# A change to a kernel

A Trainium2 kernel in raw Bass. Each change is traced through the code before it is run; then its result is given, and at the end why.

## The inputs

From the reference program:

~~~python
D_MODEL = 1024
BATCH = 1
SEQ = 512
DEPTH = 1
DEC_BATCH = 8
DEC_SEQ = 16
PAST_LEN = 256
CHUNK = 64
Q_BLOCK = 128
ROPE_THETA = 10000.0
EPS = 1e-6
RET_HEADS = 4
RET_DK = D_MODEL // RET_HEADS
RET_DV = 2 * RET_DK
RET_W_QK = RET_HEADS * RET_DK
RET_W_V = RET_HEADS * RET_DV
DIFF_HEADS = 8
DIFF_DH = D_MODEL // (2 * DIFF_HEADS)
DIFF_DV = 2 * DIFF_DH
DIFF_W_QK = DIFF_HEADS * 2 * DIFF_DH
DIFF_W_V = DIFF_HEADS * DIFF_DV
N_BRANCHES = 2
IN_COLS = 2 * RET_W_QK + 2 * RET_W_V + 2 * DIFF_W_QK + DIFF_W_V + N_BRANCHES * D_MODEL
N_GROUPS = 4
EXPERTS_PER_GROUP = 4
N_EXPERTS = N_GROUPS * EXPERTS_PER_GROUP
TOP_K = 2
D_EXPERT = 512
kernel_name = 'hybrid_retention_diffattn_hmoe_stream_step'
~~~

The reference program's inputs, by name, type and shape:

~~~text
x_prompt: float32 [1, 512, 1024]
x_sample: float32 [8, 16, 1024]
c_prompt: float32 [1, 1024]
c_sample: float32 [8, 1024]
cache_diff_k: float32 [1, 8, 256, 8, 128]
cache_diff_v: float32 [1, 8, 256, 8, 128]
state_ret: float32 [1, 8, 4, 256, 512]
w_ada: float32 [1, 1024, 6144]
b_ada: float32 [1, 6144]
norm1_g: float32 [1, 1024]
w_in: float32 [1, 1024, 11264]
diff_qnorm_g: float32 [1, 64]
diff_knorm_g: float32 [1, 64]
diff_lambda_q1: float32 [1, 64]
diff_lambda_k1: float32 [1, 64]
diff_lambda_q2: float32 [1, 64]
diff_lambda_k2: float32 [1, 64]
diff_subln_g: float32 [1, 128]
w_br_ret: float32 [1, 2048, 1024]
w_br_diff: float32 [1, 1024, 1024]
w_out: float32 [1, 1024, 1024]
norm2_g: float32 [1, 1024]
w_group: float32 [1, 1024, 4]
b_group: float32 [1, 4]
w_expert_router: float32 [1, 1024, 16]
b_expert: float32 [1, 16]
w1: float32 [1, 16, 1024, 512]
w3: float32 [1, 16, 1024, 512]
w2: float32 [1, 16, 512, 1024]
~~~

## The kernel

This version passes the check below. Parts that the changes do not touch are left out, as marked.

~~~python
import math
from contextlib import ExitStack
from typing import NamedTuple
import numpy as np
import concourse.bass as bass
from concourse import mybir
F32 = mybir.dt.float32
F32R = mybir.dt.float32r
I32 = mybir.dt.int32
BF16 = mybir.dt.bfloat16
ALU = mybir.AluOpType
ACT = mybir.ActivationFunctionType
AX = mybir.AxisListType.X
# ... lines 14 to 22 left out
NP_T = SEQ // P
KT = D_MODEL // P
RH, RDK, RDV = 4, 256, 512
DH, DDH, DDV = 8, 64, 128
# ... lines 27 to 33 left out
W = 512
# ... lines 35 to 48 left out
class Links:
    def __init__(self, eng, sem, base=0):
        self.eng, self.sem, self.base, self.n = eng, sem, base, 0
    def __call__(self, ins):
        self.n += 1
        ins.then_inc(self.sem, 1)
# ... lines 55 to 96 left out
        before = [0] * NT
# ... lines 98 to 105 left out
def retention_order():
# ... lines 107 to 112 left out
    for h in range(RH + 1):
# ... lines 114 to 127 left out
        ad, sp = unit()
        jobs += ad + sp + [("T", h, t) for t in ROPE_ORDER]
        pieces += [f"V{h}", f"G{h}"]
        banks += [(f"V{h}", five), (f"G{h}", five), (f"AV{h}", four)]
# ... lines 132 to 138 left out
def phase_r(nc, io, K):
# ... lines 140 to 146 left out
    with ExitStack() as ctx:
        sem = lambda name: K.semaphore("r_" + name)
        many = lambda name, n: [sem(f"{name}{i}") for i in range(n)]
        raw, lo, hi = K.ring
        S = nc.alloc_sbuf_tensor_at("r_S", [P, 8, RDV], F32, offset=K.wts_at + 32768)
# ... lines 152 to 166 left out
        v4_hi = sb("r_v4_hi", [P, RDV], F32R, at=at_oT + 12288)
        v4_lo = sb("r_v4_lo", [P, RDV], F32R, at=at_oT + 14336)
# ... lines 169 to 194 left out
        pj = K.pj
# ... lines 196 to 205 left out
        pj_done, pj_free = sem("pj_done"), many("pj_free", NT)
# ... lines 207 to 211 left out
        v4_split, vk_out, vk_in = map(sem, ("v4_split", "vk_out", "vk_in"))
# ... lines 213 to 239 left out
        def bank_done(eng, name, t):
            eng.wait_ge(pj_done, o.done[name, t])
        def bank_taken(eng, name, t):
            eng.wait_ge(pj_free[t], o.turn[name, t] + 1)
# ... lines 244 to 254 left out
        def _(sp):
# ... lines 256 to 260 left out
            def load_piece(name, p):
# ... lines 262 to 270 left out
                else:
                    c0 = {"V": COL_RV + h * RDV, "G": COL_RG + h * RDV, "GR": COL_GATE + h * W, "DQ": COL_DQ, "DK": COL_DK}[name[:-1]]
# ... lines 273 to 280 left out
                    job_taken(sp, "SP", u - 2)
                sp.dma_start(mod[P - 1:P, u % 2], io["b_ada"][:, unit_cols(u)]).then_inc(ub_in[u % 2], 16)
                c = unit_cols(u).start % D_MODEL
                sp.dma_start(g2[0:9, u % 2], io["norm2_g"][:, c:c + UW].broadcast_to([9, UW])).then_inc(ub_in[u % 2], 16)
            def send_unit(u):
                job_taken(sp, "SP", u)
                seg, c = unit_cols(u).start // D_MODEL, unit_cols(u).start % D_MODEL
                sp.dma_start(io["mods"][0, seg - 2, 0:9, c:c + UW], spr[0:9, u % 2]).then_inc(m_out[u % 2], 16)
            def load_S(h, q):
                n = h * 2 + q // 2
                if n:
                    sp.wait_ge(S_out[q % 2], 64 * n)
                for j in range(4):
                    d, b = stream(4 * q + j)
                    sp.dma_start(S[:, q % 2 * 4 + j], io["state_ret"][0, b, h, d * P:(d + 1) * P, :]).then_inc(S_in[q % 2], 16)
            def store_S(h, q):
                for j in (2, 3):
                    job_taken(sp, "U", h, 4 * q + j)
                for j in range(4):
                    d, b = stream(4 * q + j)
                    sp.dma_start(io["o_state_s"][0, b, h, d * P:(d + 1) * P, :], S[:, q % 2 * 4 + j]).then_inc(S_out[q % 2], 16)
            def store_Sp(h):
                for d in range(2):
                    job_taken(sp, "S", h, d)
                    sp.dma_start(io["o_state_p"][0, 0, h, d * P:(d + 1) * P, :], S_p[:, d]).then_inc(Sp_out, 16)
            vk_home = io["yg"][0:4 * P].rearrange("(u q l) c -> q u l c", q=4, l=DEC_L)
            def send_k(h):
                sp.wait_ge(z_done, 5 * h + 5)
                if h:
                    sp.wait_ge(vk_in, 128 * h)
# ... lines 311 to 318 stand in the diff
                    s = u // 4
                    sp.dma_start(vk[64 * s:64 * s + 64, u % 4].bitcast(F32), io["yg"][64 * u:64 * u + 64, 0:RDV + RDK]).then_inc(vk_in, 16)
            def load_tab(h):
                if h:
                    sp.wait_ge(kd_done, h * NP_T)
                    sp.wait_ge(z_done, h * 5)
                    job_taken(sp, "C", h - 1, 2)
                    job_taken(sp, "C", h - 1, 3)
                sp.dma_start(tab[:], io["tab_ret"][h]).then_inc(tab_in, 16)
            sp.dma_start(c10[0:1], io["c_prompt"]).then_inc(s_c, 16)
            sp.dma_start(c10[1:9], io["c_sample"]).then_inc(s_c, 16)
            sp.dma_start(c10[9:10], io["norm1_g"]).then_inc(s_ident, 16)
            sp.dma_start(K.ident[:], io["ident"]).then_inc(s_ident, 16)
            for t in range(NP_T):
                sp.dma_start(x[:, t], io["x_prompt"][0, t * P:(t + 1) * P, :]).then_inc(x_in[t], 16)
            sp.dma_start(x[:, NP_T], io["x_sample"].rearrange("b l d -> (b l) d")).then_inc(x_in[NP_T], 16)
            load_ada(0)
            sp.dma_start(sel[:], io["sel"][:, 2 * P:2 * P + 16]).then_inc(s_sel, 16)
            sp.wait_ge(mod_zero, 1)
            sp.dma_start(modA[P - 1:P], io["b_ada"][:, 0:4 * W]).then_inc(s_bias, 16)
            load_ada(1)
            for p in range(2):
                load_piece("QK0", p)
            load_ada(2)
            load_ada(3)
            for p in (2, 3):
                load_piece("QK0", p)
            sp.dma_start(rope[:], io["rope_ret"]).then_inc(rope_in, 16)
            sp.dma_start(K.g16[:], io["g16"]).then_inc(rope_in, 16)
            load_tab(0)
            u = 0
            for i, name in enumerate(weights[1:]):
                was, h = weights[i], int(weights[i][-1])
                if was[0] == "G" and was[1] != "R":
                    spread_vk(h)
                for p in range(4 if name != "DK0" else 3):
                    load_piece(name, p)
                    if was[0] == "V":
# ... lines 357 to 396 left out
                    elif was[0] == "G" and was[1] != "R":
# ... lines 398 to 410 left out
        def _(pool):
            def split_lo(name, p):
                pool.wait_ge(hi_done, o.piece[name, p] + 1)
                pool.tensor_tensor(lo[:, p], raw[:, p], hi[:, p].bitcast(F32), ALU.subtract).then_inc(lo_done, 1)
            pool.memset(modA[96:P], 0.0).then_inc(mod_zero, 1)
            pool.wait_ge(mod_zero, 1)
            pool.memset(mod[96:P], 0.0).then_inc(mod_zero, 1)
            pool.wait_ge(mod_zero, 2)
            for name in weights:
                h = int(name[-1])
                for p in range(4 if name != "DK0" else 3):
                    split_lo(name, p)
                    if name[0] == "G" and name[1] != "R" and p == 0:
                        if h == 0:
                            pool.memset(qz[:], 0.0).then_inc(qz_set, 1)
                            pool.wait_ge(qz_set, 1)
                        pool.wait_ge(tab_in, 16 * h + 16)
                        job_taken(pool, "T", h, NP_T)
                        for d in range(2):
                            diag = qz[:, d].rearrange("p b c -> p (b c)")
                            diag = bass.AP(tensor=diag.tensor, offset=diag.offset, ap=[list(diag.ap[0]), [2 * 32, 4], [32 + DEC_L, 2], [1, DEC_L]])
                            pool.tensor_tensor(diag, qkT[:, d, SEQ:].rearrange("p (j e l) -> p j e l", e=2, l=DEC_L),
                                               tab[:, T_QDEC:T_QDEC + P].rearrange("p (j e l) -> p j e l", e=2, l=DEC_L),
                                               ALU.mult).then_inc(z_done, 1)
                        row, by = qk[:, NP_T, 1], tab[:, T_KROW:T_KROW + 1]
                        if h:
                            pool.wait_ge(vk_out, 128 * h)
                        pool.tensor_scalar(k4_lo[:].bitcast(F32), row, by, None, ALU.mult).then_inc(z_done, 1)
                        pool.wait_ge(z_done, 5 * h + 3)
                        pool.tensor_copy(k4_hi[:], k4_lo[:].bitcast(F32)).then_inc(z_done, 1)
# ... lines 441 to 448 stand in the diff
                                .then_inc(kd_done, 1)
        @block.scalar
        def _(act):
            act.wait_ge(s_c, 32)
            act.activation(c10[0:9], c10[0:9], ACT.Silu).then_inc(silu_done, 1)
            act.wait_ge(cT_done, 1)
            act.wait_ge(zeroed, 1)
            cT = pj[4][:, 0:10 * KT].rearrange("p (k c) -> p k c", c=10)
            act.activation(cS[:, :, 0:9], cT[:, :, 0:9], ACT.Copy).then_inc(cT_taken, 1)
            act.activation(gT[:].unsqueeze(2), cT[:, :, 9:10], ACT.Copy).then_inc(cT_taken, 1)
            for t in range(NT):
                act.wait_ge(x_in[t], 16)
                if t:
                    act.wait_ge(sumsq_x, t)
                act.activation(sq[:], x[:, t], ACT.Square, accum_out=st[:, 0, t:t + 1]).then_inc(sumsq_x, 1)
            act.wait_ge(var_x, 1)
            act.activation(st[:, 2, 0:NT], st[:, 1, 0:NT], ACT.Sqrt).then_inc(std_x, 1)
            act.wait_ge(rstd_x, 1)
            for t in range(3):
                act.activation(x[:, t], x[:, t], ACT.Copy, scale=st[:, 3, t:t + 1]).then_inc(xn_done, 1)
            def take_xT(q):
                act.wait_ge(xT_done, q + 1)
                act.activation(xT[quarter(q)], pj[q % 4][:].rearrange("p (k c) -> p k c", c=P), ACT.Copy).then_inc(xT_a, 1)
            def take_mod(i):
                act.wait_ge(mod_done, i + 1)
                if i == 0:
                    act.wait_ge(mod_zero, 1)
                act.activation(modA[0:105, BEGIN[i] * W:(BEGIN[i] + 1) * W], sm[i % 2][0:105], ACT.Copy).then_inc(mod_copied, 1)
            def hi_h(k):
                act.wait_ge(h_done, k + 1)
                act.activation(K.hT_hi[:, k], xT[:, k], ACT.Copy).then_inc(h_hi, 1)
            def split_hi(name, p):
                act.wait_ge(loaded[p], loads[name, p])
                act.activation(hi[:, p], raw[:, p], ACT.Copy).then_inc(hi_done, 1)
            def take(name, dst, func, done=None):
                for t in range(NT):
                    bank_done(act, name, t)
                    act.activation(dst(t), pj[t][:], func).then_inc(pj_free[t], 1)
            def take_unit(u):
                job_done(act, "AD", u)
                act.wait_ge(ub_in[u % 2], 32 * (u // 2 + 1))
                act.activation(mod[0:105, u % 2], job_bank("AD", u)[0:105, 0:UW], ACT.Copy).then_inc(job_free("AD", u), 1)
            def squares(h, t):
                bank, base = (X, RH * 0) if t == NP_T else (pj[t], 0)
                if t == NP_T:
                    act.wait_ge(x_done, h + 1)
                else:
                    bank_done(act, f"AV{h}", t)
# ... lines 497 to 499 left out
            def take_state(h, d):
# ... lines 501 to 503 left out
                act.activation(S_p[:, d], job_bank("S", h, d)[:], ACT.Copy).then_inc(job_free("S", h, d), 1)
            def take_oT(h, t):
                job_done(act, "O", h, t)
                act.activation(oT_hi[:, :, t * P:(t + 1) * P], job_bank("O", h, t)[:].rearrange("p (k c) -> p k c", c=P),
                               ACT.Copy).then_inc(oT_hi_done, 1)
# ... lines 509 to 525 left out
            for h in range(RH + 1):
# ... lines 527 to 535 left out
                    act.activation(st[:, 2, 0:NT], st[:, 1, 0:NT], ACT.Sqrt).then_inc(std_done, 1)
                    split_hi(b, 1)
                    take_oT(h - 1, 2)
                    take_oT(h - 1, 3)
                    split_hi(b, 2)
                    take_oT(h - 1, 4)
                if h < RH:
                    follow = f"BR{h - 1}" if h else "V0"
                    if h == 0:
                        for p in range(3):
                            split_hi("V0", p)
                    take(first, lambda t: qk[:, t].rearrange("p a c -> p (a c)"), ACT.Copy)
                    split_hi(follow, 3)
                else:
                    take(first, lambda t: qk[:, t].rearrange("p a c -> p (a c)"), ACT.Sigmoid)
                    split_hi(f"BR{h - 1}", 3)
                if h:
                    follow = f"V{h}" if h < RH else "GR1"
                    take_unit(u + 1)
                    split_hi(follow, 0)
                    split_hi(follow, 1)
                    take_unit(u + 2)
                    split_hi(follow, 2)
                    split_hi(follow, 3)
                    u += 3
                if h == RH:
                    break
                take_unit(u)
                u += 1
                for p in range(3):
# ... lines 566 to 577 stand in the diff
                    split_hi(follow, p)
                take(f"G{h}", lambda t: gate[:, t], ACT.Silu)
                squares(h, 0)
                squares(h, 1)
                split_hi(follow, 3)
                squares(h, 2)
                squares(h, 3)
                for d in range(2):
                    take_state(h, d)
            for p in range(3):
                split_hi("DQ0", p)
            take("GR1", lambda t: v[:, t], ACT.Sigmoid)
            split_hi("DQ0", 3)
            for p in range(3):
                split_hi("DK0", p)
        @block.vector
        def _(dve):
            links = Links(dve, link)
            dve.memset(cS[:], 0.0).then_inc(zeroed, 1)
            dve.wait_ge(sumsq_x, NT)
            dve.tensor_scalar(st[:, 1, 0:NT], st[:, 0, 0:NT], 1.0 / D_MODEL, EPS, ALU.mult, ALU.add).then_inc(var_x, 1)
            dve.wait_ge(std_x, 1)
            rsqrt_steps(dve, links, st[:, 3, 0:NT], st[:, 1, 0:NT], st[:, 2, 0:NT], st[:, 4, 0:NT])
            dve.sem_inc(rstd_x, 1)
            for t in (3, 4):
                dve.tensor_scalar(x[:, t], x[:, t], st[:, 3, t:t + 1], None, ALU.mult).then_inc(xT_d, 1)
            for q in range(1, 2 * NT, 2):
                dve.wait_ge(xT_done, q + 1)
                dve.tensor_copy(xT[quarter(q)], pj[q % 4][:].rearrange("p (k c) -> p k c", c=P)).then_inc(xT_d, 1)
            def modulate(half):
# ... lines 608 to 620 left out
                def lo_h(k):
                    dve.wait_ge(h_hi, k + 1)
                    dve.tensor_tensor(K.hT_lo[:, k], xT[:, k], K.hT_hi[:, k].bitcast(F32), ALU.subtract).then_inc(h_lo, 1)
# ... lines 624 to 627 left out
                    dve.tensor_scalar(xT[:, k, 0:SEQ], xT[:, k, 0:SEQ], scl[:, k, 0:1], shf[:, k, 0:1], ALU.mult, ALU.add)
                    links.sync()
                    dve.tensor_tensor(tail, part, both(shf, k), ALU.add).then_inc(h_done, 1)
                    if k % 4:
                        lo_h(k - 1)
                lo_h(4 * half + 3)
            modulate(0)
            modulate(1)
            def rotate(h, t):
                bank_taken(dve, f"QK{h}", t)
                a = qk[:, t].rearrange("p a (e c) -> p (a e) c", e=2)
                cos = bc(rope[:, t, 0].unsqueeze(1), [P, 4, P])
                sin = bc(rope[:, t, 1].unsqueeze(1), [P, 4, P])
                t1 = tmp[:, 0].rearrange("p (a e c) -> p a e c", a=2, e=2)
                t2 = tmp[:, 1].rearrange("p (a e c) -> p a e c", a=2, e=2)
                ae = qk[:, t].rearrange("p a (e c) -> p a e c", e=2)
                n = h * NT + ROPE_ORDER.index(t)
                if n:
                    dve.wait_ge(roped, n)
                links(dve.tensor_tensor(tmp[:, 0].rearrange("p (a c) -> p a c", a=4), a, cos, ALU.mult))
                links(dve.tensor_tensor(tmp[:, 1].rearrange("p (a c) -> p a c", a=4), a, sin, ALU.mult))
                links.sync()
                dve.tensor_tensor(ae[:, :, 0], t1[:, :, 0], t2[:, :, 1], ALU.subtract)
                dve.tensor_tensor(ae[:, :, 1], t1[:, :, 1], t2[:, :, 0], ALU.add).then_inc(roped, 1)
            def take_T(h, t):
                job_done(dve, "T", h, t)
                dve.tensor_copy(qkT[:, :, t * P:(t + 1) * P], job_bank("T", h, t)[:].rearrange("p (k c) -> p k c", c=P)) \
                   .then_inc(job_free("T", h, t), 1)
            def decay(h, j):
                n, c0 = (scoff[j + 1] - scoff[j], T_DEC) if j < NP_T else (P, T_SMP)
                job_done(dve, "C", h, j)
# ... lines 659 to 664 stand in the diff
                   .then_inc(job_free("U", h, u), 1)
            def gated_o(h, t):
                dve.wait_ge(sumsq, h * NT + t + 1)
                if t < NP_T:
                    bank_taken(dve, f"G{h}", t)
                    dve.tensor_tensor(gate[:, t], pj[t][:], gate[:, t], ALU.mult).then_inc(pj_free[t], 1)
                else:
                    dve.tensor_tensor(gate[:, t], X[:], gate[:, t], ALU.mult).then_inc(x_free, 1)
            def lo_oT(h, t):
                dve.wait_ge(oT_hi_done, h * NT + t + 1)
                s = (slice(None), slice(None), slice(t * P, (t + 1) * P))
                dve.tensor_tensor(oT_lo[s], job_bank("O", h, t)[:].rearrange("p (k c) -> p k c", c=P),
                                  oT_hi[s].bitcast(F32), ALU.subtract).then_inc(job_free("O", h, t), 1)
            def take_spread(u):
                job_done(dve, "SP", u)
                if u >= 2:
                    dve.wait_ge(m_out[u % 2], 16 * (u // 2))
                src, dst = job_bank("SP", u)[0:9, 0:UW], spr[0:9, u % 2]
                if unit_cols(u).start // D_MODEL == 4:
                    ins = dve.scalar_tensor_tensor(dst, src, 1.0, g2[0:9, u % 2], ALU.add, ALU.mult)
                else:
                    ins = dve.tensor_copy(dst, src)
                ins.then_inc(job_free("SP", u), 1)
            def add_branch(h, j, t):
                bank_done(dve, f"BR{h}" + "ab"[j], t)
                a = K.acc_ret[:, t, j * W:(j + 1) * W]
                if h == 0:
                    ins = dve.tensor_scalar(a, pj[t][:], st[:, 3, t:t + 1], None, ALU.mult)
                else:
                    ins = dve.scalar_tensor_tensor(a, pj[t][:], st[:, 3, t:t + 1], a, ALU.mult, ALU.add)
                ins.then_inc(pj_free[t], 1)
            dve.wait_ge(rope_in, 32)
            u = 0
            for h in range(RH + 1):
# ... lines 699 to 711 left out
                        rotate(h, 0)
                        rotate(h, 4)
                        rotate(h, 1)
                        take_spread(u + 1)
                    else:
                        take_spread(u + 1)
                    for t in range(NT):
                        add_branch(g, 0, t)
                    if h < RH:
                        rotate(h, 2)
                        rotate(h, 3)
                    for t in range(NT):
                        add_branch(g, 1, t)
                    take_spread(u + 2)
                    u += 3
                if h == RH:
                    break
                if h == 0:
                    rotate(h, 0)
                    rotate(h, 4)
                    take_spread(u)
                    rotate(h, 1)
                    take_T(h, 0)
                    rotate(h, 2)
                    take_T(h, 4)
                    rotate(h, 3)
                    for t in (1, 2, 3):
                        take_T(h, t)
                else:
                    take_spread(u)
# ... lines 742 to 747 stand in the diff
                    update(h, i)
                for t in range(NP_T):
                    gated_o(h, t)
            for j, name in enumerate(("GR0", "GR1")):
                src = (qk[:].rearrange("p t a c -> p t (a c)"), v)[j]
                for t in range(NT):
                    bank_taken(dve, name, t)
                    bank_taken(dve, f"BR{RH - 1}" + "ab"[j], t)
                    a = K.acc_ret[:, t, j * W:(j + 1) * W]
                    dve.tensor_tensor(a, a, src[:, t], ALU.mult).then_inc(fin, 1)
        @block.tensor
        def _(pe):
            pe.wait_ge(s_ident, 32)
            pe.wait_ge(silu_done, 1)
            for k in range(KT):
                last = pe.transpose(pj[4][:, 10 * k:10 * k + 10], c10[:, k * P:(k + 1) * P], K.ident[0:10, 0:10])
            last.then_inc(cT_done, 1)
            pe.wait_ge(cT_taken, 2)
            def stay_busy(n):
                for i in range(n):
                    pe.matmul(pj[4][:, 0:P], K.ident[:], K.ident[:], start=True, stop=True)
            stay_busy(36)
            def ada(i):
                pe.wait_ge(a_in[i], 32)
                if i >= 2:
                    pe.wait_ge(mod_copied, i - 1)
                for k in range(KT):
                    j = k % NH
                    last = pe.matmul(sm[i % 2][32 * j:32 * j + 32], cS[:, k], ada_raw[i][:, k], start=(k < NH), stop=(k >= KT - NH))
                last.then_inc(mod_done, 1)
# ... lines 778 to 788 left out
            def turn_x(q):
# ... lines 790 to 793 left out
                    pe.wait_ge(xn_done, t + 1)
                if q >= 4:
                    if q % 2:
                        pe.wait_ge(xT_d, (q - 4) // 2 + 1 + 2)
                    else:
                        pe.wait_ge(xT_a, (q - 4) // 2 + 1)
                for a in range(4):
                    k = 4 * (q // NT) + a
                    last = pe.transpose(pj[q % 4][:, a * P:(a + 1) * P], x[:, t, k * P:(k + 1) * P], K.ident[:])
                last.then_inc(xT_done, 1)
            def small(*job):
                n = o.job[job]
                if n >= 2:
                    pe.wait_ge(sm_free[n % 2], n // 2)
                return sm[n % 2]
            def project(name, stat_hi, stat_lo, between):
                parts = [("", range(KT))] if name[:2] != "BR" else [("a", range(4)), ("b", range(4))]
                for part, ks in parts:
                    for k in ks:
                        i = k + (4 if part == "b" else 0)
                        p, kk = i // 2, i % 2
                        between(i)
                        if kk == 0:
                            pe.wait_ge(lo_done, o.piece[name, p] + 1)
                        if name == "QK0":
                            pe.wait_ge(h_lo, k + 1)
                        for t in range(NT):
                            if k == 0:
                                turn = o.turn[name + part, t]
                                if turn:
                                    pe.wait_ge(pj_free[t], turn)
                                if part:
                                    job_taken(pe, "O", int(name[-1]), t)
                            s = slice(t * P, (t + 1) * P)
                            last = mm3(pe, pj[t][:], stat_hi[:, k, s], stat_lo[:, k, s], hi[:, p, kk], lo[:, p, kk],
                                       k == 0, k == ks[-1])
                            if k == ks[-1]:
                                last.then_inc(pj_done, 1)
                        if kk and k != ks[-1]:
                            last.then_inc(used, 1)
            def unit(u):
                out = small("AD", u)
                pe.wait_ge(u_in, 16 * (u + 1))
                for k in range(KT):
                    j = k % NH
                    last = pe.matmul(out[32 * j:32 * j + 32, 0:UW], cS[:, k], uraw[:, k], start=(k < NH), stop=(k >= KT - NH))
                last.then_inc(sm_done, 1)
            def spread(u):
                job_taken(pe, "AD", u)
                out = small("SP", u)
                pe.matmul(out[0:9, 0:UW], sel[:, 0:9], mod[:, u % 2], start=True, stop=True).then_inc(sm_done, 1)
            def turn_qk(h, t):
                pe.wait_ge(roped, h * NT + ROPE_ORDER.index(t) + 1)
                out = small("T", h, t)
                for a in range(4):
                    last = pe.transpose(out[:, a * P:(a + 1) * P], qk[:, t, a // 2, (a % 2) * P:(a % 2 + 1) * P], K.ident[:])
                last.then_inc(sm_done, 1)
            def scores(h, j):
                for t in range(j, NP_T) if j < NP_T else (NP_T,):
                    job_taken(pe, "T", h, t)
                out = small("C", h, j)
                ke = slice(j * P, (j + 1) * P)
                qs = slice(j * P, SEQ) if j < NP_T else ke
                w = qs.stop - qs.start
                for d in range(2):
                    last = pe.matmul(out[:, 0:w], qkT[:, 2 + d, ke], qkT[:, d, qs], start=(d == 0), stop=(d == 1))
                last.then_inc(sm_done, 1)
            def values(h, i):
                name = f"AV{h}"
                if o.turn[name, i]:
                    pe.wait_ge(pj_free[i], o.turn[name, i])
                for j in range(i + 1):
                    bank_taken(pe, f"V{h}", j)
                    job_taken(pe, "C", h, j)
                    c = scoff[j] + (i - j) * P
                    last = pe.matmul(pj[i][:], scT[:, c:c + P], v[:, j], start=(j == 0), stop=(j == i))
                last.then_inc(pj_done, 1)
            def sample_values(h):
                if h:
                    pe.wait_ge(x_free, h)
                bank_taken(pe, f"V{h}", NP_T)
# ... lines 875 to 898 left out
            def turn_o(h, t):
                if t < NP_T:
                    bank_taken(pe, f"AV{h}", t)
# ... lines 902 to 983 left out
            for h in range(RH + 1):
# ... lines 985 to 992 left out
                project(f"V{h}", *hT, lambda i: in_v(h, u, i))
                u += 1
                project(f"G{h}", *hT, lambda i: in_gate(h, i))
# ... lines 996 to 1017 left out
        self.bank = (((0, 1, 2, 0, 1), (2, 0, 1, 2, 0)), ((1,) * NT, (0, 1, 2, 0, 1)))[i]
# ... lines 1019 to 1030 left out
    def stream(self, h, after, every=4, count=DEC_B):
# ... lines 1032 to 1050 left out
class Jobs:
    def __init__(self, halves):
        self.number, self.bank, self.turn = {}, {}, {}
# ... lines 1054 to 1057 left out
        for h in range(STEPS * len(DIFF_GROUPS)):
            for at in halves:
# ... lines 1060 to 1065 left out
                if some(at.s_valued(h)):
                    add(1, "V", i, at.s_valued(h))
# ... lines 1068 to 1087 left out
class Experts:
    def __init__(self, nc, io, K, ctx, banks):
        self.io, self.K = io, K
        sem = lambda name: K.semaphore("m_" + name)
# ... lines 1092 to 1143 left out
        self.U, self.V, self.Y, self.T, self.AT, self.X = banks[0], banks[1], banks[2:4], banks[4:6], banks[6], banks[7]
# ... lines 1145 to 1196 left out
    def spread_banks(self, t):
        return (self.U, self.V) if t in (0, 4) else (self.T[0], self.T[1]) if t == 1 else (self.AT, self.X) if t == 2 else (self.Y[0], self.Y[1])
# ... lines 1199 to 1208 left out
    def run_sp(self, sp):
        io = self.io
        R = self.rounds(sp)
        with sp.Fori(0, R) as r:
# ... lines 1213 to 1233 left out
    def run_pool(self, pool):
        R = self.rounds(pool)
# ... lines 1236 to 1238 left out
        with pool.Fori(0, R) as r:
# ... lines 1240 to 1269 left out
    def run_act(self, act):
        R = self.rounds(act)
        with act.Fori(0, R) as r:
            def high_part(n):
# ... lines 1274 to 1278 left out
                act.activation(self.hi[self.slot(n)][:], self.raw[self.slot(n)][:], ACT.Copy).then_inc(self.hi_done, 1)
            def take_x(e):
                for k in range(2):
                    act.wait_ge(self.t_done, r * (2 * N_EXP) + 2 * e + k + 1)
                    act.activation(self.xT[e % 2][0][:, 4 * k:4 * k + 4], self.T[k][:].rearrange("p (k c) -> p k c", c=P), ACT.Copy) \
# ... lines 1284 to 1289 left out
            def take_y(e, j):
# ... lines 1291 to 1294 left out
                if i < 0:
                    act.activation(self.yst[e % 2][:, j * W:(j + 1) * W], self.Y[j][:], ACT.Copy).then_inc(self.y_taken, 1)
                else:
                    act.wait_ge(self.w_in, r * 32 + 32)
                    act.activation(self.y_hi[i][:, j * W:(j + 1) * W], self.Y[j][:], ACT.Copy, scale=self.w_slot[:, i, i:i + 1]).then_inc(self.y_taken, 1)
            def weigh_rows(t):
                act.wait_ge(self.gath[t], r * 32 + 32)
                act.activation(self.gx[0][t][:], self.gx[0][t][:], ACT.Copy, scale=self.wv[:, 0, t:t + 1]).then_inc(self.weighed, 1)
            def take_a(e):
                act.wait_ge(self.at_done, r * N_EXP + e + 1)
                act.activation(self.aT[e][0][:], self.AT[:].rearrange("p (k c) -> p k c", c=P), ACT.Copy).then_inc(self.at_hi, 1)
# ... lines 1306 to 1340 left out
    def run_dve(self, dve, R, weigh):
        kind = lambda t: 0 if t < NP_T else 1
        with dve.Fori(0, R) as r:
            LINKS = 19
            links = Links(dve, self.link, r * LINKS)
            def do(ins):
                links(ins)
# ... lines 1348 to 1360 left out
            def low_part(n):
                s = self.slot(n)
                dve.wait_ge(self.hi_done, r * (PIECES - 4) + n - 4 + 1)
                dve.tensor_tensor(self.lo[s][:], self.raw[s][:], self.hi[s][:].bitcast(F32), ALU.subtract).then_inc(self.lo_done, 1)
# ... lines 1365 to 1367 left out
            def take_slots(first, end):
                dve.wait_ge(self.slots_done, r * N_EXP + end)
                dve.tensor_scalar(self.si[:, first:end], self.list_bank(first)[:, first:end], 1024.0, None, ALU.add).then_inc(self.slots_taken, 1)
                if end == N_EXP:
                    dve.scalar_tensor_tensor(self.idx[:], bc(self.list_bank(first)[:, N_EXP - 2:N_EXP].unsqueeze(2), [P, 2, NT]), -BIG,
                                             bc(self.tok_in[:, :, 0].unsqueeze(1), [P, 2, NT]), ALU.add, ALU.subtract).then_inc(self.idx_done, 1)
            def take_x(e):
                for k in range(2):
                    s = slice(4 * k, 4 * k + 4)
                    dve.wait_ge(self.t_hi, r * (2 * N_EXP) + 2 * e + k + 1)
                    dve.tensor_tensor(self.xT[e % 2][1][:, s], self.T[k][:].rearrange("p (k c) -> p k c", c=P),
                                      self.xT[e % 2][0][:, s].bitcast(F32), ALU.subtract).then_inc(self.t_lo, 1)
            def low_y(i, j):
                s = slice(j * W, (j + 1) * W)
                dve.wait_ge(self.y_taken, r * (2 * N_EXP) + 2 * (N_EXP - 2 + i) + j + 1)
                dve.scalar_tensor_tensor(self.y_lo[i][:, s], self.Y[j][:], self.w_slot[:, i, i:i + 1], self.y_hi[i][:, s].bitcast(F32),
                                         ALU.mult, ALU.subtract).then_inc(self.y_lo_done, 1)
# ... lines 1385 to 1389 left out
            def multiply(e):
                dve.wait_ge(self.su_done, r * N_EXP + e + 1)
                dve.wait_ge(*self.piece_used(r, first_piece("W3", e) + 3))
                dve.tensor_tensor(self.su[:], self.su[:], self.V[:], ALU.mult).then_inc(self.a_done, 1)
            def take_a(e):
                dve.wait_ge(self.at_hi, r * N_EXP + e + 1)
                dve.tensor_tensor(self.aT[e][1][:], self.AT[:].rearrange("p (k c) -> p k c", c=P), self.aT[e][0][:].bitcast(F32), ALU.subtract) \
# ... lines 1397 to 1465 left out
    def run_pe(self, pe):
        K = self.K
        R = self.rounds(pe)
        with pe.Fori(0, R) as r:
# ... lines 1470 to 1525 left out
            def third(e):
                if e:
                    pe.wait_ge(self.a_done, r * N_EXP + e)
                for p in range(4):
                    up(first_piece("W3", e) + p, p, self.V, e)
# ... lines 1531 to 1579 left out
def phase_d(nc, io, K):
# ... lines 1581 to 1586 left out
    with ExitStack() as ctx:
        sem = lambda name: K.semaphore("d_" + name)
# ... lines 1589 to 1671 left out
        pj = K.pj
        B = [ctx.enter_context(nc.psum_tensor(f"d_B{i}", [P, W], F32)) for i in range(3)]
        loaded, hi_done, lo_done, used = many("w_loaded", 4), sem("w_hi_done"), sem("w_lo_done"), sem("w_used")
        pj_done, pj_free = sem("pj_done"), many("pj_free", NT)
# ... lines 1676 to 1691 left out
        moe = Experts(nc, io, K, ctx, pj + B)
# ... lines 1693 to 1702 left out
        def turned_bank(t, a):
            return pj[4] if t < NP_T - 1 or a == 0 else B[t - 3]
        def piece_source(name, p):
# ... lines 1706 to 1710 left out
            col = {"Q": COL_DQ, "K": COL_DK, "V": COL_DV, "GD": COL_GATE + D_MODEL}[name[:-1]]
# ... lines 1712 to 1714 left out
        def piece_used(eng, name, p):
            if p < 3:
                eng.wait_ge(used, 3 * group(name) + p + 1)
            else:
                bank_done(eng, name, NT - 1)
        def bank_done(eng, name, t):
            eng.wait_ge(pj_done, group(name) * NT + t + 1)
        def bank_taken(eng, name, t):
            eng.wait_ge(pj_free[t], (group(name) if name != "Q0" else -1) + 2)
# ... lines 1724 to 1738 left out
        def _(sp):
# ... lines 1740 to 1751 left out
            def load_vc(i, j):
                if j:
                    job_done(sp, "V", i, j - 1)
# ... lines 1755 to 1774 left out
            for s in range(STEPS * len(DIFF_GROUPS)):
                name, m = place(s)
                for half in halves:
# ... lines 1778 to 1790 left out
                    if name == ("Q1", "GD0")[i] and m == 4:
                        for t in range(NT):
                            bank_taken(sp, f"V{i}", t)
# ... lines 1794 to 1796 left out
                if name == "BR0" and m == 5:
                    job_done(sp, "O", 0, NT - 1)
                    job_done(sp, "V", 1, DEC_B // 2 - 1)
# ... lines 1800 to 1803 left out
                if name == "BR0" and m == 15:
                    bank_done(sp, "GD1", NT - 1)
# ... lines 1806 to 1842 left out
        def _(pool):
# ... lines 1844 to 1859 left out
            def low_part_out(p):
# ... lines 1861 to 1863 left out
                pool.tensor_tensor(lo[:, p], raw[:, p], hi[:, p].bitcast(F32), ALU.subtract).then_inc(lo_done, 1)
            for i in range(2):
                block_q(i)
            for q in range(4):
                pool.wait_ge(o_hi_done, q + 1)
                pool.tensor_tensor(o_lo[:, q], o_raw[:, q], o_hi[:, q].bitcast(F32), ALU.subtract).then_inc(o_lo_done, 1)
# ... lines 1870 to 1872 left out
            for p in range(4):
                pool.wait_ge(moe.hi0_done, p + 1)
                pool.tensor_tensor(moe.lo0[p][:], moe.raw0[p][:], moe.hi0[p][:].bitcast(F32), ALU.subtract).then_inc(moe.lo0_done, 1)
# ... lines 1876 to 1881 left out
        def _(act):
            def split_hi(name, p):
                act.wait_ge(loaded[p], 16 * (group(name) + (p == 3)))
                act.activation(hi[:, p], raw[:, p], ACT.Copy).then_inc(hi_done, 1)
            def take_rows(i, a):
                if i and a:
                    act.wait_ge(krow_out, 32)
                for t in range(NT):
                    if (i, a) != (0, 0):
                        bank_done(act, "QK"[a] + str(i), t)
                    act.activation(rows[a][:, t], pj[t][:], ACT.Copy).then_inc(pj_free[t], 1)
            def square_rows(i, a, t):
                job = norm_index(i, a) * NT + t
                bank_taken(act, "QK"[a] + str(i), t)
# ... lines 1896 to 1900 left out
            def take(name, dst, func):
                for t in range(NT):
                    bank_done(act, name, t)
                    act.activation(dst(t), pj[t][:], func).then_inc(pj_free[t], 1)
            def take_T(i, a, t):
# ... lines 1906 to 1908 left out
                act.activation((qT, kT)[a][i][:, :, t * P:(t + 1) * P], job_bank("T", i, a, t)[:].rearrange("p (h c) -> p h c", c=P),
                               ACT.Copy).then_inc(job_free("T", i, a, t), 1)
# ... lines 1911 to 1919 left out
            def take_A(i, u):
# ... lines 1921 to 1924 left out
                act.activation(AT[:, 0:nk // P].rearrange("p b c -> p (b c)"), job_bank("A", i, u)[:, 0:nk], ACT.Copy) \
                   .then_inc(job_free("A", i, u), 1)
            def square_o(i, n, x):
                job_taken(act, *(("P", i, n) if n < U else ("V", i, n - U)))
# ... lines 1929 to 1931 left out
            def take_keys(i, b):
                for k in range(2):
# ... lines 1934 to 1936 left out
                    act.activation(kcT[:, :, k * P:(k + 1) * P], job_bank("K", i, b, k)[:].rearrange("p (h c) -> p h c", c=P),
                                   ACT.Copy).then_inc(job_free("K", i, b, k), 1)
# ... lines 1939 to 1946 left out
            def take_O(i, t):
# ... lines 1948 to 1951 left out
                if t < NP_T:
                    act.activation(oT[i][0][:, :, t * P:(t + 1) * P], src.rearrange("p (h c) -> p h c", c=P), ACT.Copy).then_inc(oT_hi_done, 1)
                else:
                    act.activation(oT[i][0][:, :, SEQ:].rearrange("p h (j c) -> p h j c", c=32),
                                   src.rearrange("p (j h c) -> p h j c", h=HH, c=32), ACT.Copy).then_inc(oT_hi_done, 1)
            take_rows(0, 0)
            for s in range(STEPS * len(DIFF_GROUPS)):
                name, m = place(s)
                if m == 0:
                    if name == "V0":
                        take_rows(0, 1)
                    elif name == "Q1":
                        take("V0", lambda t: v0[:, t], ACT.Copy)
# ... lines 1965 to 1968 left out
                    elif name == "GD0":
                        act.wait_ge(spilled, 16)
                        take("V1", lambda t: v1[:, t], ACT.Copy)
                    elif name == "GD1":
                        take("GD0", lambda t: sg[:, t, 0:W], ACT.Copy)
                    elif name == "BR0":
                        take("GD1", lambda t: sg[:, t, W:], ACT.Sigmoid)
                if name == "BR0" and 6 <= m < 6 + NT:
                    bank_taken(act, "GD0", m - 6)
# ... lines 1978 to 1985 left out
                if (name, m) in (("BR0", 17), ("BR1", 4), ("BR1", 9), ("BR1", 14)):
                    p = 0 if name == "BR0" else m // 5 + 1
                    act.wait_ge(o_loaded[p], 16)
                    act.activation(o_hi[:, p], o_raw[:, p], ACT.Copy).then_inc(o_hi_done, 1)
# ... lines 1990 to 2013 left out
            def take_merged(t):
                for a in range(2):
# ... lines 2016 to 2018 left out
                    act.activation(mT[t % 2][0][:, 4 * a:4 * a + 4], B[a][:].rearrange("p (k c) -> p k c", c=P), ACT.Copy).then_inc(m_hi, 1)
# ... lines 2020 to 2028 left out
            def take_h2(t, a):
# ... lines 2030 to 2032 left out
                act.activation(h2T[t % 2][:, 4 * a:4 * a + 4], turned_bank(t, a)[:].rearrange("p (k c) -> p k c", c=P), ACT.Copy).then_inc(h_taken, 1)
# ... lines 2034 to 2037 left out
            for t in range(NT):
# ... lines 2039 to 2049 left out
                if t < NP_T:
                    act.wait_ge(moe.loaded0[t], 16)
                    act.activation(moe.hi0[t][:], moe.raw0[t][:], ACT.Copy).then_inc(moe.hi0_done, 1)
# ... lines 2053 to 2061 left out
        def _(dve):
            links = Links(dve, link)
            def do(ins):
                links(ins)
# ... lines 2066 to 2084 left out
            def lambdas():
                dve.wait_ge(lam_exp, 1)
                do(dve.tensor_tensor(lam[:, 4:5], lam[:, 3:4], lam[:, 2:3], ALU.subtract))
                do(dve.tensor_scalar(lam[:, 4:5], lam[:, 4:5], LAM_INIT, None, ALU.subtract))
# ... lines 2089 to 2091 left out
            def head_squares(i, a, t):
                job = norm_index(i, a) * NT + t
                dve.wait_ge(squared, job + 1)
                ins = dve.tensor_reduce(st[:, 0, t * 8:(t + 1) * 8], tmp[:, t % 2].rearrange("p (g c) -> p g c", c=DDH), AX, ALU.add)
                ins.then_inc(reduced, 1)
# ... lines 2097 to 2101 left out
            def rotate(i, a, t):
                n = norm_index(i, a) * NT + t
                bank_taken(dve, "QK"[a] + str(i), t)
# ... lines 2105 to 2113 left out
                dve.tensor_tensor(xx[:, :, 0], t1[:, :, 0], t2[:, :, 1], ALU.subtract)
# ... lines 2115 to 2118 left out
                dve.tensor_reduce(sm[:, u % 4, 2 + m:3 + m], job_bank("S", i, u, m)[:, 0:unit_of(u)[2]], AX, ALU.max, negate=True) \
# ... lines 2120 to 2147 left out
            def s_fold(i, b):
# ... lines 2149 to 2151 left out
                if b >= 2:
                    job_done(dve, "V", i, b // 2 - 1)
                elif i:
                    job_done(dve, "V", 0, DEC_B // 2 - 1)
# ... lines 2156 to 2158 left out
            def s_take_o(i, j):
                job_done(dve, "V", i, j)
                dve.tensor_copy(o[i][:, NP_T, j * P:(j + 1) * P], job_bank("V", i, j)[:, 0:P]).then_inc(job_free("V", i, j), 1)
# ... lines 2162 to 2165 left out
            def o_norm(i, t):
                for h in range(HH):
                    x, n = o[i][:, t, h * P:(h + 1) * P], t * HH + h
                    ins = dve.scalar_tensor_tensor(x, x, so[:, 3, n:n + 1], gsub[:], ALU.mult, ALU.mult)
                ins.then_inc(normed, 1)
            def lo_O(i, t):
# ... lines 2172 to 2179 left out
                dve.tensor_tensor(los, src, his.bitcast(F32), ALU.subtract).then_inc(job_free("O", i, t), 1)
            def low_part(name, p):
                n = piece_number(name, p)
                dve.wait_ge(hi_done, n + 1)
                dve.tensor_tensor(lo[:, p], raw[:, p], hi[:, p].bitcast(F32), ALU.subtract).then_inc(lo_done, 1)
            constants_ready()
            for s in range(STEPS * len(DIFF_GROUPS)):
# ... lines 2187 to 2233 left out
                if name == "BR1" and m == 0:
                    for t in range(NT):
                        bank_done(dve, "BR0", t)
                        dve.wait_ge(gate_done, t + 1)
                        dve.tensor_tensor(sg[:, t, 0:W], pj[t][:], sg[:, t, 0:W], ALU.mult).then_inc(pj_free[t], 1)
                    dve.wait_ge(acc_in, 16)
                    for t in range(NT):
                        bank_taken(dve, "BR0", t)
                        dve.tensor_tensor(acc[:, t, 0:W], acc[:, t, 0:W], sg[:, t, 0:W], ALU.add).then_inc(fin, 1)
            def merge(t):
                bank_done(dve, "BR1", t)
                bank_taken(dve, "GD1", t)
                dve.tensor_tensor(sg[:, t, W:], pj[t][:], sg[:, t, W:], ALU.mult).then_inc(pj_free[t], 1)
                bank_taken(dve, "BR1", t)
                dve.tensor_tensor(acc[:, t, W:], acc[:, t, W:], sg[:, t, W:], ALU.add).then_inc(fin, 1)
            def lo_merged(t):
                for a in range(2):
                    k = slice(4 * a, 4 * a + 4)
                    dve.wait_ge(m_hi, 2 * t + a + 1)
                    dve.tensor_tensor(mT[t % 2][1][:, k], B[a][:].rearrange("p (k c) -> p k c", c=P), mT[t % 2][0][:, k].bitcast(F32),
                                      ALU.subtract).then_inc(free[a], 1)
            def add_out(t, j):
# ... lines 2256 to 2259 left out
                dve.tensor_tensor(gated[:, j], pj[b][:], gt1[:, kind(t), half_of(j)], ALU.mult).then_inc(pj_free[b], 1)
                dve.wait_ge(pj_free[b], LAST + t // 2 + 1)
# ... lines 2262 to 2309 left out
            dve.tensor_tensor(s4[:, 0], L[:, :, 0:NG], four(s1[:, 0]), ALU.subtract).then_inc(shifted, 1)
# ... lines 2311 to 2318 left out
            dve.tensor_tensor(s1[:, 4], s1[:, 2], s1[:, 1], ALU.subtract).then_inc(shifted, 1)
# ... lines 2320 to 2328 left out
            R = moe.rounds(dve)
# ... lines 2330 to 2348 left out
            moe.run_dve(dve, R, weigh)
        @block.tensor
        def _(pe):
# ... lines 2352 to 2381 left out
            def values(i, u):
                t, h, nk = unit_of(u)
                job_taken(pe, "A", i, u)
                for j in range(t + 1):
                    bank_taken(pe, f"V{i}", j)
# ... lines 2387 to 2416 left out
            def s_values(i, j):
# ... lines 2418 to 2420 left out
                bank_taken(pe, f"V{i}", NP_T)
                out = small("V", i, j)
# ... lines 2423 to 2457 left out
            def step(name, k, t):
                g, p, kk = group(name), k // 2, k % 2
                if k == 0:
                    pe.wait_ge(pj_free[t], g + 1)
# ... lines 2462 to 2468 left out
                last = mm3(pe, pj[t][:], stands[0][:, q, s], stands[1][:, q, s], hi[:, p, kk], lo[:, p, kk], k == 0, k == KT - 1)
# ... lines 2470 to 2489 left out
            def out_columns(t, j):
                b = out_bank(t, j)
                pe.wait_ge(pj_free[b], LAST + t // 2)
                for k in range(KT):
# ... lines 2494 to 2499 left out
                    last = mm3(pe, pj[b][:], mT[t % 2][0][:, k], mT[t % 2][1][:, k], w[0][:, p, kk], w[1][:, p, kk], k == 0, k == KT - 1)
                last.then_inc(w_done, 1)
            def turn_h2(t, a):
                q = 2 * t + a
                pe.wait_ge(h2_done, q + 1)
                if q == 0:
                    pe.wait_ge(pj_free[4], LAST)
# ... lines 2507 to 2514 left out
            def stay_busy(n):
                for i in range(n):
                    pe.matmul(pj[3][:, 0:P], K.ident[:], K.ident[:], start=True, stop=True)
# ... lines 2518 to 2553 left out
            pe.wait_ge(pj_free[3], LAST + 2)
# ... lines 2555 to 2631 left out
def program(nc, io, stop=None):
    with ExitStack() as ctx:
# ... lines 2634 to 2640 left out
        K.pj = [ctx.enter_context(nc.psum_tensor(f"pj{i}", [P, W], F32)) for i in range(NT)]
# ... lines 2642 to 2649 left out
        for name, phase in (("R", phase_r), ("D", phase_d)):
# ... lines 2651 to 2654 left out
            if name == "R":
# ... lines 2656 to 2679 left out
~~~

## The check

Each version is built for the chip and then run in the instruction-level simulator with its race detector on. The run must end, and the outputs must be finite and agree with the reference within bounds. A version can fail by a data race, a semaphore race, a deadlock, NaN or inf, wrong values, a read of memory that it has not written, or a refusal by the build. The simulator fills memory that was never written with NaN and refuses most reads of bytes that still belong to an earlier tile.

## Change 1, to the kernel above

~~~diff
--- before.py
+++ after.py
@@ -311,8 +311,9 @@
                 for q in range(4):
                     sp.dma_start(vk_home[q, :, :, RDV:RDV + RDK], (k4_hi, k4_lo)[q % 2][:].bitcast(F32)).then_inc(vk_out, 16)
             def spread_vk(h):
-                sp.wait_ge(v4_split, h + 1)
                 for q in range(4):
+                    if q % 2 == 0:
+                        sp.wait_ge(v4_split, 2 * h + q // 2 + 1)
                     sp.dma_start(vk_home[q, :, :, 0:RDV], (v4_hi, v4_lo)[q // 2][:].bitcast(F32)).then_inc(vk_out, 16)
                 sp.wait_ge(vk_out, 128 * (h + 1))
                 for u in range(DEC_B):
@@ -441,8 +442,6 @@
                         pool.wait_ge(z_done, 5 * h + 4)
                         pool.tensor_tensor(k4_lo[:], k4_lo[:].bitcast(F32), k4_hi[:].bitcast(F32), ALU.subtract).then_inc(z_done, 1)
                     if name[0] == "G" and name[1] != "R" and p == 2:
-                        bank_taken(pool, f"V{h}", NP_T)
-                        pool.tensor_tensor(v4_lo[:], v[:, NP_T], v4_hi[:].bitcast(F32), ALU.subtract).then_inc(v4_split, 1)
                         job_done(pool, "T", h, NP_T - 1)
                         for t in range(NP_T):
                             pool.tensor_tensor(qk[:, t, 1], qk[:, t, 1], bc(tab[:, T_KDEC + t:T_KDEC + t + 1], [P, RDK]), ALU.mult) \
@@ -566,12 +565,9 @@
                     split_hi(f"G{h}", p)
                 for t in range(NT):
                     bank_done(act, f"V{h}", t)
-                    ins = act.activation(v[:, t], pj[t][:], ACT.Copy)
                     if t == NP_T:
-                        if h:
-                            act.wait_ge(vk_out, 128 * h)
-                        ins = act.activation(v4_hi[:], pj[t][:], ACT.Copy)
-                    ins.then_inc(pj_free[t], 1)
+                        act.wait_ge(v4_split, 2 * h + 2)
+                    act.activation(v[:, t], pj[t][:], ACT.Copy).then_inc(pj_free[t], 1)
                 split_hi(f"G{h}", 3)
                 follow = f"QK{h + 1}" if h + 1 < RH else "GR0"
                 for p in range(3):
@@ -659,6 +655,13 @@
                 dve.wait_ge(tab_in, 16 * h + 16)
                 dve.tensor_tensor(scT[:, scoff[j]:scoff[j] + n], job_bank("C", h, j)[:, 0:n], tab[:, c0:c0 + n], ALU.mult) \
                    .then_inc(job_free("C", h, j), 1)
+            def split_v4(h):
+                bank_done(dve, f"V{h}", NP_T)
+                if h:
+                    dve.wait_ge(vk_out, 128 * h)
+                dve.tensor_copy(v4_hi[:], pj[NP_T][:]).then_inc(v4_split, 1)
+                dve.wait_ge(v4_split, 2 * h + 1)
+                dve.tensor_tensor(v4_lo[:], pj[NP_T][:], v4_hi[:].bitcast(F32), ALU.subtract).then_inc(v4_split, 1)
             def update(h, u):
                 job_done(dve, "U", h, u)
                 dve.scalar_tensor_tensor(S[:, u % 8], S[:, u % 8], K.g16[:, h:h + 1], job_bank("U", h, u)[:], ALU.mult, ALU.add) \
@@ -742,6 +745,7 @@
                     for t in ROPE_ORDER:
                         take_T(h, t)
                 u += 1
+                split_v4(h)
                 for j in (4, 0, 1, 2, 3):
                     decay(h, j)
                 for i in range(8):
~~~

### Trace

1. The hunks in order:
   - `spread_vk` (SP): the single wait `v4_split >= h+1` becomes a wait at q=0 and one at q=2, for `2h + q//2 + 1`.
   - Pool, gate weights, p==2: the wait `bank_taken V{h},NP_T` and the `v4_lo` subtraction are removed.
   - ACT, V drain: the `v4_hi` copy and the `vk_out` wait leave. For t==4 it now waits `v4_split >= 2h+2`, then does one copy and one increment of `pj_free[4]`.
   - DVE: new `split_v4(h)` reads PSUM `pj[4]`, writes `v4_hi` and `v4_lo`, and increments `v4_split` twice.
   - DVE loop: `split_v4(h)` is called after the T jobs and before `decay`.

2. Counts of `v4_split`. DVE is now the only printed incrementer. h=0: copy gives 1, subtraction gives 2. h=2: 5, 6. h=3: 7, 8. SP at q=0 waits 2h+1 (1, 5, 7) and sends `v4_hi` for q=0,1, since `q // 2` is 0. At q=2 it waits 2h+2 (2, 6, 8) and sends `v4_lo`. Each wait matches the buffer sent. ACT waits 2, 6, 8. The subtraction follows DVE's own wait for 2h+1, so the two increments cannot swap, and no other increment can meet a wait.

3. Read-after-write inside `split_v4`. The Trainium skill, on VectorE, says that the DRAIN does not make a same-engine read of fresh data safe. Here `dve.wait_ge(v4_split, 2 * h + 1)` stands between the `v4_hi` write and its read.

4. Is `pj[4]` full when DVE reads it, and does it stay so? `bank_done(dve, f"V{h}", NP_T)` waits on PE's `pj_done`, incremented by the last matmul of that bank. PE next writes `pj[4]` for G{h} after `pj_free[4]`, which only ACT increments for this turn, after waiting 2h+2. Both DVE reads are finished by then.

5. Bank collision. The Trainium skill's PSUM page says that ScalarE and VectorE reads of one bank × quadrant collide, reads against reads included. ACT reads `pj[4]` only after `act.wait_ge(v4_split, 2 * h + 2)`, so after both DVE reads. ACT's t=0..3 copies touch `pj[0..3]`, other banks. The old second increment path is gone too: `pj_free[4]` still rises by exactly one per V turn.

6. Overwriting `v4_hi`/`v4_lo` for h≥1 while SP's earlier DMAs read them? Per head, `send_k` issues four DMAs (64) and `spread_vk` four (64), in all 128. DVE waits `vk_out >= 128*h`. Can later DMAs fill that count? SP itself waits `vk_out >= 128*(h+1)` inside `spread_vk(h)` before going on, so all 128 of a head land before the next head's DMAs. At h=1 the count is 128, at h=3 384. The DVE wait precedes both writes and covers both buffers.

7. DRAM side. `v4_hi` rows may now leave before `v4_lo` exists; they fill different q slots of `vk_home`. Overwriting `yg` while the previous head's read-back runs is held by `vk_in >= 128*h` in `send_k(h)`; the printed calls put `spread_vk` after the gate pieces, and the `send_k` call is in left-out lines that the change does not touch. SP's own final `vk_out` wait still precedes the read-back.

8. The removed Pool wait. What followed it on Pool: `job_done(pool, "T", h, NP_T - 1)` and the `qk[:, t, 1]` scaling for t=0..3. The T transposes read those bytes; the order is 0,4,1,2,3 as the h=0 code shows, so the job for t=3 is last and its wait covers the others. `tab` was waited for at p==0. `v` is not touched by these. Pool's next `split_lo` for p=3 waits for `hi_done`, which ACT gives after its V drain. Nothing printed leaned on the removed wait.

9. The removed ACT wait on `vk_out` protected only `v4_hi`, which ACT no longer writes. ACT also inherits it through `v4_split`.

10. First writes at h=0 and memory sharing. `v4_hi` sits at `at_oT + 12288`, 512×4 = 2048 bytes, and `v4_lo` starts at 14336, adjoining and not overlapping. Could an earlier tenant of that region still be in use? The V0 bank completes after all QK0 matmuls, which need every `h_lo`, hence the x transposes and ada products. `v4_lo` is written earlier than before, but the old ACT write of its neighbour began at this same `pj_done` point. The region's exact tenants are in left-out lines.

11. Legality. `tensor_copy` from PSUM fp32 to an F32R SBUF tile is legal on VectorE. The subtraction has one PSUM input and one SBUF input, within the one-PSUM-input rule. Shapes are all [128,512]. The value is the same: `v[:,4]` was a copy of `pj[4]`, so high plus low still rebuilds it.

12. Deadlock: DVE now blocks on the end of V{h} before any `decay`. Does PE need a decay to finish V{h}? `small` waits for the release of the job two earlier, so a third C job inside V would hang: C4 and C0 fit, C1 needs C4's release. `in_v(h, u, i)` is left out. It takes u, and the job list starts `ad + sp + T`: 1+1+5 = 7 jobs. `in_gate(h, i)` takes no u and looks like the home of scores. V's matmuls also need `lo_done` pieces (Pool, ACT splits), which precede ACT's V drain.

13. Other cycles. ACT at t=4 waits on DVE; before `split_v4(h)` DVE needs `take_spread` and the T jobs. Their ACT inputs include `take_unit(u)` and the drain of the QK{h} banks, both earlier in ACT's queue. For h≥1 DVE also needs branch banks and `oT_hi_done`, also earlier on ACT. DVE's `vk_out` wait needs SP's `spread_vk(h-1)`, which needs `v4_split` 2h, already given. G pieces 0..2 are split by ACT before its V drain, and piece 3 after it, when V is done. No cycle closes in the printed lines.

14. Weighing: the riskiest new access is DVE reading `pj[4]` beside ACT's read of the same bank; `act.wait_ge(v4_split, 2 * h + 2)` closes it. The remaining doubt is a hang if several scores run inside V{h}, which the printed job order argues against. The forecast is that the version will pass.

Verdict before the run: it passes the check (chance of passing: 86 in 100).

### Result

The version passed the check. It also gave the right result on a Trainium2 chip.

## Why change 1 passed

A near version failed with a data race:

~~~text
PsumBankConflict: PSUM bank conflict (core 0): Activation READ(pj4) and the earlier DVE READ(pj4) both use PSUM bank 4, partitions 0-31, and nothing orders them: the earlier instruction is DVE instruction #77 and engine Activation is only synchronized with DVE instructions through #74.
Prior Instruction I-1596 : DVE TensorCopy wait:S[r_pj_done]>=10 out=[dt.float32r@r_v4_hi_68_set:[[512, 128], [1, 512]]] in=[dt.float32@pj4_set:[[512, 128], [1, 512]]]  update:S[r_v4_split]++1
[cut]
~~~

From that version to this one:

~~~diff
--- before.py
+++ after.py
@@ -566,4 +566,6 @@
                 for t in range(NT):
                     bank_done(act, f"V{h}", t)
+                    if t == NP_T:
+                        act.wait_ge(v4_split, 2 * h + 2)
                     act.activation(v[:, t], pj[t][:], ACT.Copy).then_inc(pj_free[t], 1)
                 split_hi(f"G{h}", 3)
@@ -827,6 +829,4 @@
                                 if part:
                                     job_taken(pe, "O", int(name[-1]), t)
-                                if name[0] == "G" and name[1] != "R" and t == NP_T:
-                                    pe.wait_ge(v4_split, 2 * int(name[-1]) + 2)
                             s = slice(t * P, (t + 1) * P)
                             last = mm3(pe, pj[t][:], stat_hi[:, k, s], stat_lo[:, k, s], hi[:, p, kk], lo[:, p, kk],
~~~

The easiest place to break was bank 4. `split_v4` makes DVE read `pj[NP_T]` twice, and ACT reads the same bank in its V drain, both released by the same `pj_done` count. The passing version puts `act.wait_ge(v4_split, 2 * h + 2)` before ACT's t == NP_T copy. That count is reached only when both DVE instructions have completed: 2 at head 0, 8 at head 3.

The near version lacked this wait. It held PE instead, with `pe.wait_ge(v4_split, 2 * int(name[-1]) + 2)`, which kept G's matmuls off the bank but left the two readers unordered. The message names them: ACT READ(pj4) against the DVE TensorCopy into `r_v4_hi`, waiting `r_pj_done` >= 10. Ten is five QK0 banks plus five V0 banks, so this is head 0.

The rule is in the message and in the Trainium skill's PSUM page: two engines may not use one bank × quadrant unordered, even when both read.

Dropping the PE wait is safe. PE's turn wait on `pj_free[4]` follows ACT's increment, which follows both DVE reads. The passing version gave the right result on the chip; no chip run of the near version is shown.

The trace in hindsight. The forecast was right. Step 5 decided it: it names read against read on `pj[4]` and closes it with ACT's wait; step 4 covers PE's overwrite through `pj_free[4]`. Recounted: `v4_split` reaches 2h+1 and 2h+2, `vk_out` gains 64 + 64 = 128 per head, and `v4_hi` ends at 12288 + 2048 = 14336. One remark in step 5 is false: there was no old second increment path. The old code rebound `ins` for t == NP_T and called `then_inc` once, so `pj_free[4]` rose by one per V turn before the change as well; the verdict does not rest on it. Step 12 rested on the unprinted `in_v` and on a guess that `unit()` adds one job of each kind; the clean run settles that no hang arises. Step 10 left the tenants of the region at `at_oT` open and step 7 left the `send_k` call unseen; the run reports no race there.

To carry over. When work on a PSUM bank moves to another engine, check that every other engine touching that bank × quadrant, readers included, is ordered with it. A wait on the next writer alone does not order two readers.
